# S5 output-matrix (C) setup: duplicated load, full-width transposes over four PSUM banks, and four-step evacuation

A Trainium2 kernel in raw Bass, reviewed for correctness before it was run.

## The reference

~~~python
import math
import jax, jax.numpy as jnp
from jax import lax
import numpy as np
D_MODEL = 2048
BATCH = 1
SEQ = 256
DEPTH = 2
S5_WIDTH = D_MODEL // 2
S5_GROUP = 16
S5_GROUPS = S5_WIDTH // S5_GROUP
S5_STATE = 64
DA_HEADS = 8
DA_HEAD_DIM = 64
DA_V_DIM = 2 * DA_HEAD_DIM
DA_WIDTH = DA_HEADS * DA_V_DIM
E_IN = 2 * S5_WIDTH + 4 * DA_WIDTH
E_OUT = S5_WIDTH + DA_WIDTH
FOX_HEADS = 16
FOX_HEAD_DIM = D_MODEL // FOX_HEADS
FOX_WIDTH = FOX_HEADS * FOX_HEAD_DIM
O_IN = 4 * FOX_WIDTH + FOX_HEADS
Q_BLOCK = 128
N_EVEN = (DEPTH + 1) // 2
N_ODD = DEPTH // 2
EPS = 1e-6
kernel_name = "hybrid_s5_diffattn_fox_block"
def _rms(x, g):
    xf = x.astype(jnp.float32)
    r = lax.rsqrt(jnp.mean(xf * xf, axis=-1, keepdims=True) + EPS)
    return (xf * r * g.astype(jnp.float32)).astype(x.dtype)
def _alibi_slopes(n):
    return np.array([2.0 ** (-8.0 * (h + 1) / n) for h in range(n)], dtype=np.float32)
def _block_sweep(block_fn, seq):
    nb = seq // Q_BLOCK
    out = lax.map(block_fn, jnp.arange(nb))
    nbk, bsz, h, qb, dv = out.shape
    return out.transpose(1, 0, 3, 2, 4).reshape(bsz, seq, h * dv)
def _complex_linear_combine(e1, e2):
    a1r, a1i, b1r, b1i = e1
    a2r, a2i, b2r, b2i = e2
    ar = a1r * a2r - a1i * a2i
    ai = a1r * a2i + a1i * a2r
    br = a2r * b1r - a2i * b1i + b2r
    bi = a2r * b1i + a2i * b1r + b2i
    return (ar, ai, br, bi)
def _s5_mixer(u, lam_re, lam_im, log_dt, b_re, b_im, c_re, c_im, d, w_glu, b_glu):
    bsz, seq, _ = u.shape
    f32 = jnp.float32
    uf = u.astype(f32).reshape(bsz, seq, S5_GROUPS, S5_GROUP)
    dt = jnp.exp(log_dt.astype(f32))[:, None]
    lr = lam_re.astype(f32)
    li = lam_im.astype(f32)
    mag = jnp.exp(lr * dt)
    ar = mag * jnp.cos(li * dt)
    ai = mag * jnp.sin(li * dt)
    den = lr * lr + li * li
    nr = ar - 1.0
    ni = ai
    kr = (nr * lr + ni * li) / den
    ki = (ni * lr - nr * li) / den
    br = b_re.astype(f32)
    bi = b_im.astype(f32)
    bbr = kr[..., None] * br - ki[..., None] * bi
    bbi = kr[..., None] * bi + ki[..., None] * br
    xr = jnp.einsum('blgh,gph->blgp', uf, bbr)
    xi = jnp.einsum('blgh,gph->blgp', uf, bbi)
    a_r = jnp.broadcast_to(ar, (1, seq, S5_GROUPS, S5_STATE))
    a_i = jnp.broadcast_to(ai, (1, seq, S5_GROUPS, S5_STATE))
    _, _, hr, hi = lax.associative_scan(_complex_linear_combine, (a_r, a_i, xr, xi), axis=1)
    y = (jnp.einsum('blgp,ghp->blgh', hr, c_re.astype(f32))
         - jnp.einsum('blgp,ghp->blgh', hi, c_im.astype(f32)))
    y = y.reshape(bsz, seq, S5_WIDTH) + d.astype(f32) * u.astype(f32)
    y = jax.nn.gelu(y)
    y = y * jax.nn.sigmoid(y @ w_glu.astype(f32) + b_glu.astype(f32))
    return y.astype(u.dtype)
def _diff_attention(q, k, v, q_gain, k_gain, lq1, lk1, lq2, lk2, out_gain, lambda_init):
    bsz, seq = q.shape[:2]
    q = _rms(q.reshape(bsz, seq, DA_HEADS, 2, DA_HEAD_DIM), q_gain.reshape(2, DA_HEAD_DIM))
    k = _rms(k.reshape(bsz, seq, DA_HEADS, 2, DA_HEAD_DIM), k_gain.reshape(2, DA_HEAD_DIM))
    q = q.transpose(0, 2, 3, 1, 4)
    k = k.transpose(0, 2, 3, 1, 4)
    v = v.reshape(bsz, seq, DA_HEADS, DA_V_DIM).transpose(0, 2, 1, 3)
    f32 = jnp.float32
    lam = (jnp.exp(jnp.sum(lq1.astype(f32) * lk1.astype(f32)))
           - jnp.exp(jnp.sum(lq2.astype(f32) * lk2.astype(f32))) + lambda_init)
    slopes = jnp.asarray(_alibi_slopes(DA_HEADS))[:, None, None, None]
    scale = DA_HEAD_DIM ** -0.5
    kpos = jnp.arange(seq)
    def blk(i):
        start = i * Q_BLOCK
        qb = lax.dynamic_slice_in_dim(q, start, Q_BLOCK, axis=3)
        s = jnp.einsum('bhcqd,bhckd->bhcqk', qb, k).astype(f32) * scale
        dist = (start + jnp.arange(Q_BLOCK))[:, None] - kpos[None, :]
        s = s - slopes * dist.astype(f32)
        s = jnp.where(dist >= 0, s, -jnp.inf)
        p = jax.nn.softmax(s, axis=-1)
        p = p[:, :, 0] - lam * p[:, :, 1]
        return jnp.einsum('bhqk,bhkd->bhqd', p.astype(v.dtype), v)
    o = _block_sweep(blk, seq).reshape(bsz, seq, DA_HEADS, DA_V_DIM)
    o = _rms(o, out_gain) * (1.0 - lambda_init)
    return o.reshape(bsz, seq, DA_WIDTH)
def _forgetting_attention(q, k, v, f_logit, b_f, q_gain, k_gain):
    bsz, seq = q.shape[:2]
    f32 = jnp.float32
    q = _rms(q.reshape(bsz, seq, FOX_HEADS, FOX_HEAD_DIM), q_gain).transpose(0, 2, 1, 3)
    k = _rms(k.reshape(bsz, seq, FOX_HEADS, FOX_HEAD_DIM), k_gain).transpose(0, 2, 1, 3)
    v = v.reshape(bsz, seq, FOX_HEADS, FOX_HEAD_DIM).transpose(0, 2, 1, 3)
    logf = jax.nn.log_sigmoid(f_logit.astype(f32) + b_f.astype(f32))
    c = jnp.cumsum(logf, axis=1).transpose(0, 2, 1)
    scale = FOX_HEAD_DIM ** -0.5
    kpos = jnp.arange(seq)
    def blk(i):
        start = i * Q_BLOCK
        qb = lax.dynamic_slice_in_dim(q, start, Q_BLOCK, axis=2)
        cq = lax.dynamic_slice_in_dim(c, start, Q_BLOCK, axis=2)
        s = jnp.einsum('bhqd,bhkd->bhqk', qb, k).astype(f32) * scale
        s = s + cq[..., :, None] - c[..., None, :]
        causal = (start + jnp.arange(Q_BLOCK))[:, None] >= kpos[None, :]
        s = jnp.where(causal, s, -jnp.inf)
        p = jax.nn.softmax(s, axis=-1)
        return jnp.einsum('bhqk,bhkd->bhqd', p.astype(v.dtype), v)
    return _block_sweep(blk, seq)
def setup_inputs(seed: int = 0) -> dict:
    key = jax.random.key(seed)
    ks = iter(jax.random.split(key, 40))
    f32 = jnp.float32
    def nrm(shape, scale):
        return jax.random.normal(next(ks), shape, f32) * scale
    ne, no, g, p, gs = N_EVEN, N_ODD, S5_GROUPS, S5_STATE, S5_GROUP
    x = nrm((BATCH, SEQ, D_MODEL), 1.0)
    e_norm = 1.0 + nrm((ne, D_MODEL), 0.02)
    e_w_in = nrm((ne, D_MODEL, E_IN), D_MODEL ** -0.5)
    e_w_out = nrm((ne, E_OUT, D_MODEL), E_OUT ** -0.5)
    n_idx = jnp.arange(p, dtype=f32)
    s5_lambda_re = -0.5 + nrm((ne, g, p), 0.01)
    s5_lambda_im = math.pi * n_idx + nrm((ne, g, p), 0.01)
    s5_log_dt = jax.random.uniform(next(ks), (ne, g), f32, math.log(1e-3), math.log(1e-1))
    s5_b_re = nrm((ne, g, p, gs), (2.0 * gs) ** -0.5)
    s5_b_im = nrm((ne, g, p, gs), (2.0 * gs) ** -0.5)
    s5_c_re = nrm((ne, g, gs, p), (2.0 * p) ** -0.5)
    s5_c_im = nrm((ne, g, gs, p), (2.0 * p) ** -0.5)
    s5_d = nrm((ne, S5_WIDTH), 1.0)
    s5_w_glu = nrm((ne, S5_WIDTH, S5_WIDTH), S5_WIDTH ** -0.5)
    s5_b_glu = nrm((ne, S5_WIDTH), 0.01)
    da_q_norm = 1.0 + nrm((ne, DA_V_DIM), 0.02)
    da_k_norm = 1.0 + nrm((ne, DA_V_DIM), 0.02)
    da_lambda_q1 = nrm((ne, DA_HEAD_DIM), 0.1)
    da_lambda_k1 = nrm((ne, DA_HEAD_DIM), 0.1)
    da_lambda_q2 = nrm((ne, DA_HEAD_DIM), 0.1)
    da_lambda_k2 = nrm((ne, DA_HEAD_DIM), 0.1)
    da_out_norm = 1.0 + nrm((ne, DA_V_DIM), 0.02)
    o_norm = 1.0 + nrm((no, D_MODEL), 0.02)
    o_w_in = nrm((no, D_MODEL, O_IN), D_MODEL ** -0.5)
    o_b_f = jax.random.uniform(next(ks), (no, FOX_HEADS), f32, 1.0, 6.0)
    o_w_out = nrm((no, FOX_WIDTH, D_MODEL), FOX_WIDTH ** -0.5)
    fox_q_norm = 1.0 + nrm((no, FOX_HEAD_DIM), 0.02)
    fox_k_norm = 1.0 + nrm((no, FOX_HEAD_DIM), 0.02)
    return {
        "x": x, "e_norm": e_norm, "e_w_in": e_w_in, "e_w_out": e_w_out,
        "s5_lambda_re": s5_lambda_re, "s5_lambda_im": s5_lambda_im, "s5_log_dt": s5_log_dt,
        "s5_b_re": s5_b_re, "s5_b_im": s5_b_im, "s5_c_re": s5_c_re, "s5_c_im": s5_c_im,
        "s5_d": s5_d, "s5_w_glu": s5_w_glu, "s5_b_glu": s5_b_glu,
        "da_q_norm": da_q_norm, "da_k_norm": da_k_norm,
        "da_lambda_q1": da_lambda_q1, "da_lambda_k1": da_lambda_k1,
        "da_lambda_q2": da_lambda_q2, "da_lambda_k2": da_lambda_k2, "da_out_norm": da_out_norm,
        "o_norm": o_norm, "o_w_in": o_w_in, "o_b_f": o_b_f, "o_w_out": o_w_out,
        "fox_q_norm": fox_q_norm, "fox_k_norm": fox_k_norm,
    }
def reference(x, e_norm, e_w_in, e_w_out, s5_lambda_re, s5_lambda_im, s5_log_dt,
              s5_b_re, s5_b_im, s5_c_re, s5_c_im, s5_d, s5_w_glu, s5_b_glu,
              da_q_norm, da_k_norm, da_lambda_q1, da_lambda_k1, da_lambda_q2, da_lambda_k2,
              da_out_norm, o_norm, o_w_in, o_b_f, o_w_out, fox_q_norm, fox_k_norm):
    e_splits = [S5_WIDTH, 2 * S5_WIDTH, 2 * S5_WIDTH + DA_WIDTH,
                2 * S5_WIDTH + 2 * DA_WIDTH, 2 * S5_WIDTH + 3 * DA_WIDTH]
    o_splits = [FOX_WIDTH, 2 * FOX_WIDTH, 3 * FOX_WIDTH, 4 * FOX_WIDTH]
    for layer in range(DEPTH):
        j = layer // 2
        if layer % 2 == 0:
            h = _rms(x, e_norm[j])
            proj = h @ e_w_in[j]
            u, z_s5, q, k, v, z_da = jnp.split(proj, e_splits, axis=-1)
            y_s5 = _s5_mixer(u, s5_lambda_re[j], s5_lambda_im[j], s5_log_dt[j],
                             s5_b_re[j], s5_b_im[j], s5_c_re[j], s5_c_im[j],
                             s5_d[j], s5_w_glu[j], s5_b_glu[j]) * jax.nn.silu(z_s5)
            lambda_init = 0.8 - 0.6 * math.exp(-0.3 * layer)
            y_da = _diff_attention(q, k, v, da_q_norm[j], da_k_norm[j],
                                   da_lambda_q1[j], da_lambda_k1[j],
                                   da_lambda_q2[j], da_lambda_k2[j],
                                   da_out_norm[j], lambda_init) * jax.nn.silu(z_da)
            x = x + jnp.concatenate([y_s5, y_da], axis=-1) @ e_w_out[j]
        else:
            h = _rms(x, o_norm[j])
            proj = h @ o_w_in[j]
            q, k, v, z, f_logit = jnp.split(proj, o_splits, axis=-1)
            y = _forgetting_attention(q, k, v, f_logit, o_b_f[j],
                                      fox_q_norm[j], fox_k_norm[j]) * jax.nn.silu(z)
            x = x + y @ o_w_out[j]
    return x
_drawn_inputs = setup_inputs
def setup_inputs(seed=0):
    import zlib
    import numpy as np
    out = dict(_drawn_inputs(seed))
    spreads = {}
    factors = {'e_norm': 4.084,
     's5_lambda_re': 64.0,
     's5_lambda_im': 55.184,
     's5_log_dt': 55.688,
     's5_b_re': 64.0,
     's5_b_im': 64.0,
     's5_c_re': 64.0,
     's5_c_im': 64.0,
     's5_b_glu': 8.0,
     'da_q_norm': 8.0,
     'da_k_norm': 8.0,
     'da_out_norm': 8.0,
     'o_norm': 8.0,
     'fox_q_norm': 8.0,
     'fox_k_norm': 8.0}
    for name, (base, spread) in spreads.items():
        noise = np.random.default_rng([zlib.crc32(name.encode()), seed]).standard_normal(out[name].shape)
        drawn = base * np.exp(spread * noise) if base else spread * noise
        out[name] = __import__('jax').numpy.asarray(drawn.astype(out[name].dtype))
    for name, factor in factors.items():
        out[name] = (out[name] * factor).astype(out[name].dtype)
    return out
~~~

## The kernel before

This version passed the check below.

Parts that the change does not touch are left out, as marked.

~~~python
from contextlib import ExitStack
import math
import numpy as np
import concourse.bass as bass
from concourse import mybir
F32 = mybir.dt.float32
F32R = mybir.dt.float32r
I32 = mybir.dt.int32
ALU = mybir.AluOpType
ACT = mybir.ActivationFunctionType
AX = mybir.AxisListType
P = 128
T = 256
NT = T // P
D = 2048
KT = D // P
CW = 512
UK = 2
UNITS = KT // UK
RING = 4
LEAD, TLEAD = 3, 2
S5W = 1024
CT = S5W // P
GP = 32
HOP = 4
NCH = T // HOP
TB = 8
TH = TB // 2
DA_PAIRS = 4
FOX_GROUPS = 4
FOX_HEADS = 4
FOX_UNITS = 4 * UNITS
HD = 128
EPS = 1e-6
FAR = 1e30
MAGIC = 1.5 * 2.0 ** 23
TWO_PI = 2.0 * math.pi
PI_A = 6.28125
PI_B = float(np.float32(round((TWO_PI - PI_A) * 2.0 ** 17) / 2.0 ** 17))
PI_C = float(np.float32(TWO_PI - PI_A - PI_B))
SIN_SCALE = 6.283185
CH_S5 = 0
CH_DA = CH_S5 + 2
CH_Z = CH_DA + 2 * DA_PAIRS
CH_GLU = CH_Z + 2
CH_OUT0 = CH_GLU + 1
CH_FOX = CH_OUT0 + D // CW
CH_OUT1 = CH_FOX + 4 * FOX_GROUPS
CH_END = CH_OUT1 + D // CW
FREE_DA = 1
FREE_Z = FREE_DA + DA_PAIRS
FREE_FOX = FREE_Z + 1
FREE_OUT1 = FREE_FOX + 2 * FOX_GROUPS
SCR, CON = 13192, 2246
LAMBDA_INIT = 0.8 - 0.6 * math.exp(-0.3 * 0)
FOX_LINKS, FOX_POOL_LINKS = 12, 4
TAB_SLOT, FAR_SLOT, BA_SLOT = [-2, -2], [-6, -1], [-11, -2]
T_SLOT = [0, 0, 0, 0]
NEAR_SLOT, HOLD_SLOT, SKIP_SLOT = [0, 4], 4, -9
X_SLOT, YN_SLOT, Y_SLOT = [3, 6], 7, [9, 9]
IN_SLOT, OUT_SLOT = [4, 8], [5, 8]
PAD_SLOT = [-4, 1]
GELU_SLOT, HIGH_SLOT = [10, 11, 11, 13], 14
QKT_SLOT = [-3, -3]
SC_SLOT = [-1, 0, 2, 3]
MIX_SLOT = [2, 5]
PT_SLOT = [4, 6]
PV_SLOT = [5, 7]
YT_SLOT = [10, 11]
V_SLOT, SILU_SLOT = 4, 5
SQUARE_SLOT, SUM_SLOT, NORM_SLOT = [9, 10], [8, 10], [10, 13]
FOX_QKT = {20: 0, 22: 1, 24: 2, 26: 3}
FOX_SC = {21: 0, 23: 1, 25: 2, 27: 3}
FOX_EXP = {22: 0, 24: 1, 26: 2, 28: 3}
FOX_PT = {29: 0, 31: 1}
LATE_PV = {1: 0, 3: 1, 5: 2, 6: 3}
LATE_PT = {2: 2, 4: 3}
LATE_YT = {3: 0, 5: 1, 7: 2, 8: 3}
# ... lines 79 to 100 left out
def build(nc, d, out_dram):
    ctx = ExitStack()
    with ctx:
        def sb(name, shape, dt=F32):
            return ctx.enter_context(nc.sbuf_tensor(name, shape, dt))
        def sem(name):
            return ctx.enter_context(nc.semaphore(name))
# ... lines 108 to 112 left out
        with nc.sbuf_tensor("early", [P, 4, CT * T], F32) as early:
# ... lines 114 to 198 left out
        nks = carve("scr", T)
        sel = carve("scr", 16)
        c_sb = carve("scr", NT, 16)
        ls = carve("scr", NT, 16)
        lsa = carve("scr", NT, 16)
        used["scr"] = main0
        glu_s = carve("scr", CT, T)
        used["scr"] = 0
        rows_e = carve("scr", P, parts=16)
        rows = carve("scr", P, parts=37)
        lamr_r = carve("scr", P, parts=GP)
        lami_r = carve("scr", P, parts=GP)
        ldt_r = carve("scr", 2, 64, parts=GP)
        ldt_in = carve("scr", 2, parts=GP)
        b_n = carve("scr", 2, GP, 16)
        c_n = carve("scr", 2, CT, 64)
        prm = [carve("scr", GP) for _ in range(20)]
        iot = carve("scr", 5 * P)
        junk = uz[:, 0:CT, :].rearrange("p a t -> p (a t)")
        assert used["scr"] <= main0
        used["scr"] = main0
        flat = carve("scr", main1 - main0)
        tab_t = [x.rearrange("p r n -> p (r n)").rearrange("p (i c) -> p i c", i=TB) for x in prod]
        bt = [flat[:, 4096 + 512 * k:4608 + 512 * k].rearrange("p (a h) -> p a h", a=GP) for k in range(2)]
        ca_t, *cc = [flat[:, at:at + 640].rearrange("p (i k h) -> p i k h", i=TB, k=5) for at in (3072, 3840, 4480)]
        ba_t = [x.rearrange("p r n -> p (r n)").rearrange("p (i s h) -> p i s h", i=TB, s=HOP) for x in prod]
        phc = carve("scr", 4, GP + 2)
        with nc.sbuf_tensor("mg", [P, TB, NCH], F32) as mg:
            pass
        wf2 = sb("wf2", [P, KT, 32], F32R)
        nck = wf2.rearrange("p a b -> p (a b)").rearrange("p (h t) -> p h t", h=2)
# ... lines 230 to 240 left out
        bank = [ctx.enter_context(nc.psum_tensor(f"bank{i}", [P, CW], F32)) for i in range(8)]
# ... lines 242 to 301 left out
        def _(sp):
            def load(c, j, src):
                dst = raw[:, j % RING, :]
                if isinstance(c, int) and (c, j) == (0, 0):
                    sp.dma_start(dst[:, 0:CW], src[:, 0, :]).then_inc(raw_half, 16)
                    sp.dma_start(dst[:, CW:2 * CW], src[:, 1, :]).then_inc(raw_in[0], 32)
                elif len(src.shape) == 3:
                    sp.dma_start(dst.rearrange("p (k n) -> p k n", k=src.shape[1]), src).then_inc(raw_in[j % RING], 32)
                else:
                    dst = dst.rearrange("p (k b n) -> p k b n", k=UK, b=2)
                    for k in range(UK):
                        sp.dma_start(dst[:, k, :, :], src[:, k, :, :]).then_inc(raw_in[j % RING], 16)
            def chunk(c, cols, rot_kt=0):
                for j in range(UNITS):
# ... lines 316 to 358 left out
        def _(pe):
# ... lines 360 to 380 left out
            def cols_unit(c, j, right, kt_of, banks, nk, width, late=False):
# ... lines 382 to 384 left out
                for a in range(nk):
# ... lines 386 to 392 left out
                    for n in range(width // P):
# ... lines 394 to 397 left out
                        w_hi, w_lo = wh[:, j % RING, at:at + P], wl[:, j % RING, at:at + P]
                        nc.tensor.matmul(o, w_hi, rh[:, kt, :], start=first and n % 2 == 0, stop=False, skip_group_check=True)
                        nc.tensor.matmul(o, w_hi, rl[:, kt, :], start=False, stop=False, skip_group_check=True)
                        mm = nc.tensor.matmul(o, w_lo, rh[:, kt, :], start=False, stop=last, skip_group_check=True)
                        if late and last and n == 3:
                            mm.then_inc(glu_half, 1)
                mm.then_inc(unit_used, 1)
            def chunk_start(pair, free):
                pe.wait_ge(acc_free[pair], free + 1)
            def qk_turn(a, h):
                if h == 0:
                    pe.wait_ge(qk_ready, 2 * a + 2)
                n = head_no(a, h)
                if a:
                    if h:
                        pe.wait_ge(x_read, 2 * a)
                    else:
                        pe.wait_ge(yt_lo, n)
                o = (trb, yb)[h]
                for b in range(2):
                    for t in range(NT):
                        at = b * T + h * HD
                        mm = nc.tensor.transpose(o[:, b * T + t * P:b * T + (t + 1) * P],
                                                 qk[:, t, at:at + HD], ident)
                mm.then_inc(qkt_ps, 1)
            def scores(a, h, comp):
                k = 2 * h + comp
                n = score_no(a, k)
                if comp == 0:
                    pe.wait_ge(qkt_sb, head_no(a, h) + 1)
                if k:
                    pe.wait_ge(sc_max, n)
                else:
                    pe.wait_ge(yt_lo, head_no(a, 0) + 1)
                for o, t, w in ((0, 1, T), (T, 0, P)):
                    mm = nc.tensor.matmul(scb[:, o:o + w], s_sb[:, 2 * h + comp, t * P:(t + 1) * P],
                                          qkt[:, h, 1, 0:w], start=True, stop=True)
                mm.then_inc(sc_ps, 1)
            def p_turn(a, h):
# ... lines 437 to 513 left out
            def fox_values(i, h):
# ... lines 515 to 521 left out
                nc.tensor.matmul(yb[:, P:2 * P], w[:, 0:P], v[0], start=True, stop=False)
                nc.tensor.matmul(yb[:, P:2 * P], w[:, P:2 * P], v[1], start=False, stop=True).then_inc(pv_ps, 1)
            def fox_y_turn(i, h):
                pe.wait_ge(y_ready, fox_no(i, h) + 2)
                pe.wait_ge(yt_lo, fox_no(i, h) + 1)
                for t in range(NT):
                    mm = nc.tensor.transpose(xb[:, t * P:(t + 1) * P], y_o[:, h % 2, t, :], ident)
                mm.then_inc(yt_ps, 1)
            def fox_early(i, s):
                if s in FOX_QKT:
                    fox_qk_turn(i, FOX_QKT[s])
                if s in FOX_SC:
                    fox_scores(i, FOX_SC[s])
                if s in FOX_PT:
                    fox_p_turn(i, FOX_PT[s])
            def fox_late(i, s, at_pv, at_pt, at_yt):
                if s in at_yt:
                    fox_y_turn(i, at_yt[s])
                if s in at_pv:
                    fox_values(i, at_pv[s])
                if s in at_pt:
                    fox_p_turn(i, at_pt[s])
            def s5_turn(i, k):
                if k == 0:
                    pe.wait_ge(ba_done, i + 1)
                    pe.wait_ge(bc_c, 2)
                    if i:
                        pe.wait_ge(gelu_done, HOP * i)
                elif k == 1:
                    pe.wait_ge(qkt_sb, head_no(i, 1) + 1)
                    if i:
                        pe.wait_ge(x_read, 2 * i)
                else:
                    pe.wait_ge(xin_sb, 4 * i + (k - 1))
                o = (xb, yb)[k % 2]
                for e in range(2):
                    for r in range(2):
                        at = (2 * e + r) * P
                        mm = nc.tensor.transpose(o[:, at:at + P], ba[:, r, 2 * k + e, :], ident)
                mm.then_inc(t_ps, 1)
            def s5_near(i, h):
# ... lines 563 to 623 left out
            pe.wait_ge(rows_in, 16)
            nc.tensor.transpose(xb[:, 0:16], rows_e, ident[0:16, 0:16]).then_inc(prm_ps, 1)
            def tiles(b):
                pe.wait_ge(x_in[b], 16)
                if b >= 2:
                    pe.wait_ge(tile_lo, 2 * (b - 1))
                for e in range(2):
                    for t in range(NT):
                        kt = 2 * b + e
                        mm = nc.tensor.transpose(bank[4 + b % 2][:, e * T + t * P:e * T + (t + 1) * P],
                                                 res[:, t, kt * P:(kt + 1) * P], ident)
                mm.then_inc(tile_ps, 1)
            def parameters():
                pe.wait_ge(par_in, 16 * 12)
                pe.wait_ge(prm_ld, 1)
                nc.tensor.transpose(xb[:, 64:96], lamr_r, ident[0:GP, 0:GP])
                nc.tensor.transpose(xb[:, 96:128], lami_r, ident[0:GP, 0:GP])
                nc.tensor.transpose(xb[:, 160:197], rows, ident[0:37, 0:37])
                pe.wait_ge(prm_rows, 1)
                nc.tensor.transpose(xb[:, 128:160], ldt_r.rearrange("p a b -> p (a b)"), ident[0:GP, 0:GP])\
                    .then_inc(prm_ps, 1)
            def c_turn(k):
                if k == 0:
                    pe.wait_ge(s5_in, 16 * 4)
                    pe.wait_ge(prm_ang, 1)
                    pe.wait_ge(rbc_done, 1)
                of = ident.rearrange("p (q g h) -> p g q h", q=4, g=2)
                for g in range(2):
                    for a in range(CT // 2 * (k % 2), CT // 2 * (k % 2 + 1)):
                        mm = nc.tensor.matmul(bank[4 + k // 2][64 * g:64 * g + 64, 64 * a:64 * a + 64],
                                              c_n[:, k // 2, a, :], of[:, g], start=True, stop=True)
                mm.then_inc(c_ps_in, 1)
            def warm(n):
                for k in range(n):
                    nc.tensor.transpose(yb[:, 0:P], ident, ident)
            for b in range(TLEAD):
                tiles(b)
                if b == 0:
                    warm(6)
            for c in range(2):
                chunk_start(c, 0)
                for j in range(UNITS):
                    if c == 0:
                        pe.wait_ge(tile_lo, UK * (j + 1))
                    cols_unit(CH_S5 + c, j, (xh, xl), lambda a: UK * j + a, acc[c], UK, CW)
                    if c == 0 and j + TLEAD < UNITS:
                        tiles(j + TLEAD)
                    if c == 1 and j == 1:
                        pe.wait_ge(diag_done, 1)
                        nc.tensor.matmul(yb[:, 0:T], ones, rbc, start=True, stop=True).then_inc(rbc_ps, 1)
                    if c == 1 and j == 2:
                        parameters()
# ... lines 676 to 714 left out
            for n in range(4):
                if n:
                    pe.wait_ge(glu_sig, CT)
                if n == 3:
                    pe.wait_ge(x1_done, 4)
# ... lines 720 to 793 left out
        def split_hi(act, c, j):
# ... lines 795 to 797 left out
            act.wait_ge(unit_used, c * UNITS + (j - RING + 2)) if not (isinstance(c, int) and c * UNITS + j < RING) else None
            nc.scalar.activation(wh[:, j % RING, :], raw[:, j % RING, :], ACT.Copy).then_inc(hi_done, 1)
        def split_lo(dve, c, j):
            if j >= UNITS:
# ... lines 802 to 806 left out
        def _(act):
            link = act_link.inc
            def bc(src, n):
                return src.rearrange("(a n) -> a n", a=1).to_broadcast([P, n])
            act.dma_start(rows_e, d["e_norm"][0].rearrange("(a n) -> a n", n=P)).then_inc(rows_in, 16)
            small = [(rows[at:at + n, :], d[name][0].rearrange("(a n) -> a n", n=P), par_in) for at, name, n in
                     ((0, "o_norm", 16), (16, "s5_d", 8), (24, "s5_b_glu", 8), (32, "da_q_norm", 1),
                      (33, "da_k_norm", 1), (34, "fox_q_norm", 1), (35, "fox_k_norm", 1), (36, "da_out_norm", 1))]
            small += [(lamr_r, d["s5_lambda_re"][0].rearrange("(a b) p -> a (b p)", b=2), par_in),
                      (lami_r, d["s5_lambda_im"][0].rearrange("(a b) p -> a (b p)", b=2), par_in),
                      (ldt_in, d["s5_log_dt"][0].rearrange("(a b) -> a b", b=2), par_in),
                      (bf, bc(d["o_b_f"][0], 16), par_in)]
            matrices = [(b_n[:, at, :, :], d[name][0].rearrange("(a b) p h -> (b p) a h", b=2), s5_in)
                      for at, name in ((0, "s5_b_re"), (1, "s5_b_im"))]
            small += [(lamv[:, k, :], bc(d[name][0], 64), bc_in) for k, name in
                      enumerate(("da_lambda_q1", "da_lambda_k1", "da_lambda_q2", "da_lambda_k2"))]
            matrices += [(c_n[:, at, :, :], d[name][0].rearrange("(a b) h p -> (b h) a p", b=8), s5_in)
                      for at, name in ((0, "s5_c_re"), (1, "s5_c_im"))]
            def tiles_up(b):
                act.wait_ge(tile_ps, b + 1)
                for e in range(2):
                    kt = 2 * b + e
                    nc.scalar.activation(xh[:, kt, :], bank[4 + b % 2][:, e * T:(e + 1) * T],
                                         ACT.Copy, scale=e_col[:, kt:kt + 1]).then_inc(tile_hi, 1)
            def squares(t):
                nc.scalar.activation(junk, res[:, t, :], ACT.Square, accum_out=ssq[:, t:t + 1]).then_inc(ssq_done, 1)
                act.wait_ge(ssq_done, t + 1)
            act.wait_ge(prm_ps, 1)
            nc.scalar.activation(e_col, xb[:, 0:16], ACT.Copy).then_inc(prm_ld, 1)
            act.wait_ge(prm_ld, 1)
            tiles_up(0)
            act.wait_ge(raw_half, 16)
            nc.scalar.activation(wh[:, 0, 0:CW], raw[:, 0, 0:CW], ACT.Copy).then_inc(hi_half, 1)
            act.wait_ge(raw_in[0], 32)
            nc.scalar.activation(wh[:, 0, CW:2 * CW], raw[:, 0, CW:2 * CW], ACT.Copy).then_inc(hi_done, 1)
            tiles_up(1)
            for j in range(1, LEAD):
                split_hi(act, 0, j)
            def chunk_tokens(half, k):
                act.wait_ge(acc_free[half], 2)
                s, q = k // 4, k % 4
                src = uz[32 * q:32 * q + 32, 4 * half:4 * half + 4, :].rearrange("p k (c s) -> p k c s", s=HOP)
                dst = u4[32 * s:32 * s + 32, 16 * half:16 * half + 16, :].rearrange("p (k q) c -> p k q c", q=4)
                ins = nc.scalar.activation(dst[:, :, q, :], src[:, :, :, HOP - 1 - s], ACT.Copy)
                if k == 15:
                    ins.then_inc(u4_done, 1)
            def c_out(r):
                act.wait_ge(c_ps_in, 2 * r + 2)
                nc.scalar.activation(bc_all[:, :, 2 + r, :], bank[4 + r][:, :].rearrange("p (b n) -> p b n", b=DA_PAIRS),
                                     ACT.Copy, scale=1.0 if r == 0 else -1.0).then_inc(bc_c, 1)
            def table(k):
                half = slice(TB * k, TB * k + TB)
                act.wait_ge(tab_ang, k + 1)
                nc.scalar.activation(cos_t[:, half, :], sin_t[:, half, :], ACT.Abs).then_inc(tab_abs, 1)
                nc.scalar.activation(sin_t[:, half, :], sin_t[:, half, :], ACT.Sin, scale=SIN_SCALE)
                act.wait_ge(tab_abs, k + 1)
                nc.scalar.activation(cos_t[:, half, :], cos_t[:, half, :], ACT.Sin, scale=-SIN_SCALE, bias=half_pi)\
                    .then_inc(tab_done, 1)
            def s5_turned(i, k):
                act.wait_ge(t_ps, 4 * i + (k + 1))
                if k == 0:
                    act.wait_ge(x_ps, 2 * i)
                nc.scalar.activation(xin[:, 2 * k:2 * k + 2, :, :].rearrange("p i r n -> p (i r n)"), (xb, yb)[k % 2][:, :],
                                     ACT.Copy).then_inc(xin_sb, 1)
            def s5_near(i, h):
                act.wait_ge(near_ps, 2 * i + (h + 1))
                if h == 0:
                    act.wait_ge(y_ps, i) if i else act.wait_ge(zeros, 2)
                    act.wait_ge(group_done, 1)
                src = (xb, yb)[h][0:32, 0:256].rearrange("p (i k c) -> p i k c", i=TH, k=HOP)
                for s in range(HOP):
                    dst = near[32 * s:32 * s + 32, TH * h:TH * h + TH, :].rearrange("p i (k g c) -> p i k g c", k=HOP, g=2)
                    for g in range(2):
                        ins = nc.scalar.activation(dst[:, :, HOP - 1 - s:HOP, g, :], src[:, :, 0:s + 1, :], ACT.Copy,
                                                   scale=of_group[0:32, g:g + 1])
                ins.then_inc(near_sb, 1)
# ... lines 883 to 899 left out
            def s5_high(i):
                act.wait_ge(gelu_done, HOP * i + HOP)
                nc.scalar.activation(yh[:, 2 * i:2 * i + 2, :], uz[:, 2 * i:2 * i + 2, :], ACT.Copy).then_inc(s5_hi, 1)
            def s5(n, s):
                for i in range(DA_PAIRS):
# ... lines 905 to 920 left out
            def params(c, j):
                if (c, j) == (1, 3):
                    act.wait_ge(prm_ps, 2)
                    nc.scalar.activation(colp[:, 16:53], xb[:, 160:197], ACT.Copy).then_inc(prm_ld, 1)
                if (c, j) == (1, 5):
                    act.wait_ge(prm_ang, 1)
                    nc.scalar.activation(prm[3], prm[2], ACT.Exp).then_inc(prm_exp, 1)
                if (c, j) == (1, 6):
# ... lines 929 to 933 left out
                    act.wait_ge(prm_ang, 3)
                    nc.scalar.activation(prm[11], prm[10], ACT.Sin, scale=SIN_SCALE).then_inc(prm_trig, 1)
                    nc.scalar.activation(prm[13], prm[10], ACT.Abs).then_inc(prm_trig, 1)
                    act.wait_ge(prm_trig, 2)
                    nc.scalar.activation(prm[12], prm[13], ACT.Sin, scale=-SIN_SCALE, bias=half_pi).then_inc(prm_trig, 1)
            for c in range(2):
                for j in range(UNITS):
# ... lines 941 to 943 left out
                    if c == 0:
                        for dst, src, arrived in small[2 * j:2 * j + 2]:
                            act.dma_start(dst, src).then_inc(arrived, 16)
                        if 5 <= j < 5 + NT:
                            squares(j - 5)
                    else:
                        if j % 2 == 0:
                            dst, src, arrived = matrices[j // 2]
                            act.dma_start(dst, src).then_inc(arrived, 16)
                        params(c, j)
                        if j >= 3:
                            for k in (2 * j - 6, 2 * j - 5):
                                chunk_tokens(k // 16, k % 16)
            def setup(s):
                for k in (10 + 2 * s, 11 + 2 * s) if s < 6 else (16 + s,):
                    chunk_tokens(k // 16, k % 16)
                if s in (6, 8):
                    c_out((s - 6) // 2)
            def gate():
                act.wait_ge(acc_free[1], FREE_FOX + 1)
                nc.scalar.activation(uz[:, CT:2 * CT, :], uz[:, CT:2 * CT, :], ACT.Silu).then_inc(silu_done, 1)
            def qk_out(i):
                act.wait_ge(unit_used, i * (2 * UNITS) + (UNITS * (CH_DA + 1) + 1))
                if not (isinstance(i, int) and i == 0):
                    act.wait_ge(qkt_ps, i * 2)
                nc.scalar.activation(qk[:, 0, :], acc[0][0][:, :], ACT.Copy, scale=r_tok[:, 0:1])
                nc.scalar.activation(qk[:, 1, :], acc[0][1][:, :], ACT.Copy, scale=r_tok[:, 1:2]).then_inc(acc_free[0], 1)
            def qk_square(i, t):
                first = isinstance(i, int) and i == 0
                act.wait_ge(acc_free[0], i + (FREE_DA + 2))
                if t or not first:
                    act.wait_ge(qk_ss, i * NT + t)
                if t == 0 and not first:
# ... lines 977 to 979 left out
            def v_out_of(i):
# ... lines 981 to 983 left out
                for t in range(NT):
                    ins = nc.scalar.activation(vz[:, t, 0:T], acc[1][t][:, 0:T], ACT.Copy, scale=r_tok[:, t:t + 1])
                ins.then_inc(v_out, 1)
            def z_out(i):
# ... lines 988 to 991 left out
            def qkt_out(a, h):
                act.wait_ge(qkt_ps, head_no(a, h) + 1)
                o = (trb, yb)[h]
                for c in range(2):
                    nc.scalar.activation(s_sb[:, 2 * h + c, 0:T], o[:, 0:T], ACT.Copy, scale=g_half[:, c:c + 1])
                nc.scalar.activation(qkt[:, h, 1, :], o[:, T:2 * T], ACT.Copy, scale=g_qk[0][:, 1:2]).then_inc(qkt_sb, 1)
            def exps(a, k):
                act.wait_ge(sc_max, score_no(a, k) + 1)
# ... lines 1000 to 1004 left out
            def pt_out(a, h):
                n = head_no(a, h)
                act.wait_ge(pt_ps, n + 1)
                nc.scalar.activation(p_t[:, h, :], trb[:, 0:3 * P], ACT.Copy).then_inc(pt_sb, 1)
            def out_squares(a, h):
                act.wait_ge(pv_ps, head_no(a, h) + 1)
# ... lines 1011 to 1014 left out
            def yt_out(a, h):
# ... lines 1016 to 1018 left out
                nc.scalar.activation(yh[:, bass.ds(kt, 1), :], (trb, scb)[h][:, 0:T].rearrange("p (a t) -> p a t", a=1), ACT.Copy,
                                     scale=g_dao).then_inc(yt_hi, 1)
            def attention(a, s):
                for h in range(2):
# ... lines 1023 to 1074 left out
            def fox_cols(i, h):
# ... lines 1076 to 1078 left out
                nc.scalar.activation(cq[:, 2 * (h % 2):2 * (h % 2) + 2].rearrange("p (a b) -> p a b", b=1),
                                     c_sb[:, :, bass.ds(place(act, FOX_HEADS * i + h), 1)], ACT.Copy).then_inc(fox_cq, 1)
            def fox_qkt_out(i, h):
                act.wait_ge(qkt_ps, fox_no(i, h) + 1)
# ... lines 1083 to 1096 left out
            def fox_pt_out(i, h):
                act.wait_ge(pt_ps, fox_no(i, h) + 1)
                act.wait_ge(pv_ps, fox_no(i, h) - 1)
                nc.scalar.activation(p_t[:, h % 2, :], trb[:, 0:3 * P], ACT.Copy).then_inc(pt_sb, 1)
            def fox_yt_out(i, h):
                act.wait_ge(yt_ps, fox_no(i, h) + 1)
# ... lines 1103 to 1139 left out
            def glu_up(n):
                act.wait_ge(glu_y, n + 1)
                nc.scalar.activation(yh[:, n, :], uz[:, n, :], ACT.Copy).then_inc(glu_hi, 1)
            nc.scalar.activation(junk2, half_pi, ACT.Sigmoid)
            for n in range(CT):
# ... lines 1145 to 1150 left out
            def x1_up(n):
                for e in range(4):
# ... lines 1153 to 1155 left out
                    nc.scalar.activation(xh[:, kt, :], bank[4 + 2 * (n % 2) + e // 2][:, e % 2 * T:(e % 2 + 1) * T],
                                         ACT.Copy, scale=o_col[:, kt:kt + 1]).then_inc(x1_hi, 1)
            def x1_keep(n):
                for t in range(NT):
# ... lines 1160 to 1173 left out
            def side(s):
                if s == 0:
                    x1_up(3)
                if s == 2:
                    act.wait_ge(wf_in, 16)
                    nc.scalar.activation(wf2[:, :, 0:16], wf, ACT.Copy).then_inc(wf_hi, 1)
                if s == 8:
                    act.wait_ge(f_ps, 1)
                    nc.scalar.activation(f_sb, yb[0:32, 0:T], ACT.Copy).then_inc(f_sbuf, 1)
                if s == 10:
                    act.wait_ge(f_z, 1)
                    nc.scalar.activation(lsa, ls, ACT.Abs).then_inc(f_abs, 1)
                    act.wait_ge(f_abs, 1)
                    nc.scalar.activation(lsa, lsa, ACT.Exp, scale=-1.0).then_inc(f_abs, 1)
                if s == 11:
                    act.wait_ge(f_exp1, 1)
                    nc.scalar.activation(lsa, lsa, ACT.Ln).then_inc(f_ln, 1)
                if s == 13:
                    act.wait_ge(c_ps, 1)
                    nc.scalar.activation(c_sb, yb[:, 64:96].rearrange("p (a b) -> p a b", a=2), ACT.Copy).then_inc(c_done, 1)
                    nc.scalar.mul(nct, yb[0:16, 128:384], -1.0).then_inc(c_done, 1)
            for s in range(FOX_UNITS):
# ... lines 1196 to 1216 left out
        def _(dve):
# ... lines 1218 to 1299 left out
                v.memset(pr[:, 0, :], 1.0)
                v.memset(pi[:, 0, :], 0.0)
                for k in (1, 2):
                    r, i = pr[:, k, :], pi[:, k, :]
                    v.tensor_tensor(t1, r, r, ALU.mult)
                    v.tensor_tensor(t2, i, i, ALU.mult)
                    link(v.scalar_tensor_tensor(out=pi[:, 2 * k, :], in0=r, scalar=2.0, in1=i, op0=ALU.mult, op1=ALU.mult))
                    link(v.tensor_tensor(pr[:, 2 * k, :], t1, t2, ALU.subtract))
                v.tensor_tensor(t1, pr[:, 1, :], pr[:, 2, :], ALU.mult)
                v.tensor_tensor(t2, pi[:, 1, :], pi[:, 2, :], ALU.mult)
                v.tensor_tensor(n, pr[:, 1, :], pi[:, 2, :], ALU.mult)
                link(v.tensor_tensor(a, pi[:, 1, :], pr[:, 2, :], ALU.mult))
                v.tensor_tensor(pr[:, 3, :], t1, t2, ALU.subtract)
                link(v.tensor_tensor(pi[:, 3, :], n, a, ALU.add))
            def b_blocks():
                dve.wait_ge(s5_in, 16 * 4)
                def wide(x):
                    return x.rearrange("p (a b) -> p a b", b=1).to_broadcast([P, GP, 16])
                br, bi = b_n[:, 0, :, :], b_n[:, 1, :, :]
                for f, (y, z), op in ((0, (br, bi), ALU.subtract), (1, (bi, br), ALU.add)):
                    v.tensor_tensor(bt[0], y, wide(kr), ALU.mult)
                    link(v.tensor_tensor(bt[1], z, wide(ki), ALU.mult))
                    link(v.tensor_tensor(bc_all[:, :, f, :], *(x.rearrange("p (b i) h -> p b (i h)", b=DA_PAIRS) for x in bt), op))
                v.memset(junk1[:, 0:1], 0.0).then_inc(bc_b, 1)
            def gains():
                dve.wait_ge(bc_in, 16 * 4)
                dve.wait_ge(prm_ld, 2)
                v.tensor_scalar(g_qk[0][:, 0:1], g_qk[0][:, 0:1], 64 ** -0.5, None, ALU.mult)
                v.tensor_scalar(g_qk[1][:, 0:1], g_qk[1][:, 0:1], float(HD) ** -0.5, None, ALU.mult)
                v.tensor_reduce(ident16, ident.rearrange("p (a h) -> p h a", h=16), AX.X, ALU.add)
                link(v.tensor_reduce(quarter, ident.rearrange("p (a h) -> p a h", h=16), AX.X, ALU.add))
                v.tensor_reduce(of_group, quarter.rearrange("p (q g) -> p g q", g=2), AX.X, ALU.add).then_inc(group_done, 1)
                link(v.memset(g_half, 0.0))
                for c in range(2):
                    rows_of = slice(64 * c, 64 * c + 64)
                    v.tensor_copy(g_half[rows_of, c:c + 1], g_qk[0][rows_of, 0:1])
                v.tensor_scalar(g_dao, g_dao, 1.0 - LAMBDA_INIT, None, ALU.mult).then_inc(slopes, 1)
# ... lines 1337 to 1345 left out
            def angles(k, part):
                batch = slice(TB * k, TB * k + TB)
                every = steps.rearrange("p (i c) -> p i c", i=1).to_broadcast([P, TB, NCH])
                def wide(x):
                    return x[:, batch].rearrange("p (i c) -> p i c", c=1).to_broadcast([P, TB, NCH])
                (hi, lo), near_, w = tab_t, cos_t[:, batch, :], sin_t[:, batch, :]
                if part == 0:
                    if k == 0:
                        dve.wait_ge(steps_done, 1)
                    v.tensor_tensor(near_, every, wide(ph_all), ALU.mult)
                    v.tensor_tensor(hi, every, wide(ph_hi), ALU.mult)
                    link(v.tensor_tensor(lo, every, wide(ph_lo), ALU.mult))
                else:
                    link(v.tensor_scalar(near_, near_, MAGIC, None, ALU.add))
                    link(v.scalar_tensor_tensor(out=w, in0=near_, scalar=-MAGIC, in1=hi, op0=ALU.add, op1=ALU.subtract))
                    link(v.tensor_tensor(w, lo, w, ALU.subtract))
                    v.tensor_scalar(w, w, 0.5, -0.5, ALU.min, ALU.max).then_inc(tab_ang, 1)
            def s5_far(i, r):
                if r == 0 and i:
                    dve.wait_ge(y_ps, i)
                if r == 0 and not i:
                    dve.wait_ge(bc_c, 2)
                    dve.wait_ge(zeros, 2)
                a_ = slice(TB * i, TB * i + TB)
                def times(o, f, k):
                    x = bc_all[:, i, 2 + f, :].rearrange("p (i k h) -> p i k h", k=1, h=16).to_broadcast([P, TB, 5, 16])
                    y = pw[:, k, :, a_].rearrange("p k (i h) -> p i k h", h=1).to_broadcast([P, TB, 5, 16])
                    return v.tensor_tensor(o, x, y, ALU.mult)
                times(cc[r], r, 0)
                link(times(ca_t, 1 - r, 1))
                flat_of = "p i k h -> p (i k h)"
                v.tensor_tensor(cc[r].rearrange(flat_of), cc[r].rearrange(flat_of), ca_t.rearrange(flat_of),
                                ALU.subtract if r else ALU.add).then_inc(cc_done, 1)
                dve.wait_ge(cc_done, 2 * i + (r + 1))
            def s5_hold(i):
                x = mag_all[:, TB * i:TB * i + TB].rearrange("p (i c) -> p i c", c=1).to_broadcast([P, TB, NCH])
                y = later.rearrange("p (i c) -> p i c", i=1).to_broadcast([P, TB, NCH])
                link(v.tensor_tensor(mg[:, :, :], x, y, ALU.mult))
            def s5_powers(i, r):
                a_ = slice(TB * i, TB * i + TB)
                def times(o, f, k):
                    x = bc_all[:, i, f, :].rearrange("p (i s h) -> p i s h", s=1, h=16).to_broadcast([P, TB, HOP, 16])
                    y = pw[:, k, 0:HOP, a_].rearrange("p s (i h) -> p i s h", h=1).to_broadcast([P, TB, HOP, 16])
                    return v.tensor_tensor(o, x, y, ALU.mult)
# ... lines 1390 to 1507 left out
            def score_in(a, k):
# ... lines 1509 to 1511 left out
                v.tensor_reduce(nmax[:, 2 * k:2 * k + 1], s_sb[:, k, T:T + P], AX.X, ALU.max, negate=True)
                v.tensor_reduce(nmax[:, 2 * k + 1:2 * k + 2], s_sb[:, k, 0:T], AX.X, ALU.max, negate=True).then_inc(sc_max, 1)
            def combine(a, h):
                dve.wait_ge(p_exp, score_no(a, 2 * h + 1) + 1)
# ... lines 1516 to 1585 left out
            def fox_score_in(i, h):
# ... lines 1587 to 1595 left out
                v.tensor_reduce(nmax[:, 2 * h:2 * h + 1], s_sb[:, h, T:T + P], AX.X, ALU.max, negate=True)
                v.tensor_reduce(nmax[:, 2 * h + 1:2 * h + 2], s_sb[:, h, 0:T], AX.X, ALU.max, negate=True).then_inc(sc_max, 1)
            def fox_head_out(i, h):
                dve.wait_ge(pv_ps, fox_no(i, h) + 1)
# ... lines 1600 to 1638 left out
            def glu_mul(n):
                if n == 0:
                    dve.wait_ge(silu_done, 1)
                dve.wait_ge(glu_sig, n + 1)
                v.tensor_tensor(glu_s[:, n, :], glu_s[:, n, :], uz[:, CT + n, :], ALU.mult).then_inc(glu_y0, 1)
                dve.wait_ge(glu_y0, n + 1)
                v.tensor_tensor(uz[:, n, :], uz[:, n, :], glu_s[:, n, :], ALU.mult).then_inc(glu_y, 1)
# ... lines 1646 to 1816 left out
_INS = ["x", "e_norm", "e_w_in", "e_w_out", "s5_lambda_re", "s5_lambda_im", "s5_log_dt", "s5_b_re", "s5_b_im",
# ... lines 1818 to 1820 left out
def kernel(**inputs):
# ... lines 1822 to 1827 left out
    for name in _INS:
        a = _np.ascontiguousarray(inputs[name])
        arrays[f"in_{name}"] = a
        args[name] = nc.dram_tensor(f"in_{name}", a.shape, _mybir.dt.from_np(a.dtype), kind="ExternalInput").ap()
    out = nc.dram_tensor("out_dram", (1, T, D), F32, kind="ExternalOutput").ap()
# ... lines 1833 to 1836 left out
~~~

## The change

The change brings the S5 C matrices into their state-major layout with plain 128x128 transposes instead of matmuls against selected identity columns. Each C tile is loaded twice side by side in `c_n`, so that one transpose puts the 64 states on both partition halves. Each of the four turns gets its own bank, and ScalarE copies the even and odd groups out of the matching halves in four steps. The waits on `s5_in` and `bc_c` rise to the new numbers of loads and copies.

~~~diff
--- before.py
+++ after.py
@@ -210,9 +210,9 @@
         lami_r = carve("scr", P, parts=GP)
         ldt_r = carve("scr", 2, 64, parts=GP)
         ldt_in = carve("scr", 2, parts=GP)
         b_n = carve("scr", 2, GP, 16)
-        c_n = carve("scr", 2, CT, 64)
+        c_n = carve("scr", 2, CT, 2 * 64).rearrange("p r a (g n) -> p r a g n", g=2)
         prm = [carve("scr", GP) for _ in range(20)]
         iot = carve("scr", 5 * P)
         junk = uz[:, 0:CT, :].rearrange("p a t -> p (a t)")
         assert used["scr"] <= main0
@@ -412,8 +412,10 @@
                     if h:
                         pe.wait_ge(x_read, 2 * a)
                     else:
                         pe.wait_ge(yt_lo, n)
+                else:
+                    pe.wait_ge(bc_c, 4)
                 o = (trb, yb)[h]
                 for b in range(2):
                     for t in range(NT):
                         at = b * T + h * HD
@@ -543,9 +545,9 @@
                     fox_p_turn(i, at_pt[s])
             def s5_turn(i, k):
                 if k == 0:
                     pe.wait_ge(ba_done, i + 1)
-                    pe.wait_ge(bc_c, 2)
+                    pe.wait_ge(bc_c, 4)
                     if i:
                         pe.wait_ge(gelu_done, HOP * i)
                 elif k == 1:
                     pe.wait_ge(qkt_sb, head_no(i, 1) + 1)
@@ -643,16 +645,15 @@
                 nc.tensor.transpose(xb[:, 128:160], ldt_r.rearrange("p a b -> p (a b)"), ident[0:GP, 0:GP])\
                     .then_inc(prm_ps, 1)
             def c_turn(k):
                 if k == 0:
-                    pe.wait_ge(s5_in, 16 * 4)
+                    pe.wait_ge(s5_in, 16 * 6)
                     pe.wait_ge(prm_ang, 1)
                     pe.wait_ge(rbc_done, 1)
-                of = ident.rearrange("p (q g h) -> p g q h", q=4, g=2)
-                for g in range(2):
-                    for a in range(CT // 2 * (k % 2), CT // 2 * (k % 2 + 1)):
-                        mm = nc.tensor.matmul(bank[4 + k // 2][64 * g:64 * g + 64, 64 * a:64 * a + 64],
-                                              c_n[:, k // 2, a, :], of[:, g], start=True, stop=True)
+                for e in range(CT // 2):
+                    a = CT // 2 * (k % 2) + e
+                    mm = nc.tensor.transpose(bank[4 + k][:, e * P:(e + 1) * P],
+                                             c_n[:, k // 2, a, :, :].rearrange("p g n -> p (g n)"), ident)
                 mm.then_inc(c_ps_in, 1)
             def warm(n):
                 for k in range(n):
                     nc.tensor.transpose(yb[:, 0:P], ident, ident)
@@ -819,10 +820,10 @@
             matrices = [(b_n[:, at, :, :], d[name][0].rearrange("(a b) p h -> (b p) a h", b=2), s5_in)
                       for at, name in ((0, "s5_b_re"), (1, "s5_b_im"))]
             small += [(lamv[:, k, :], bc(d[name][0], 64), bc_in) for k, name in
                       enumerate(("da_lambda_q1", "da_lambda_k1", "da_lambda_q2", "da_lambda_k2"))]
-            matrices += [(c_n[:, at, :, :], d[name][0].rearrange("(a b) h p -> (b h) a p", b=8), s5_in)
-                      for at, name in ((0, "s5_c_re"), (1, "s5_c_im"))]
+            matrices += [(c_n[:, at, :, g, :], d[name][0].rearrange("(a b) h p -> (b h) a p", b=8), s5_in)
+                      for at, name in ((0, "s5_c_re"), (1, "s5_c_im")) for g in range(2)]
             def tiles_up(b):
                 act.wait_ge(tile_ps, b + 1)
                 for e in range(2):
                     kt = 2 * b + e
@@ -849,12 +850,16 @@
                 dst = u4[32 * s:32 * s + 32, 16 * half:16 * half + 16, :].rearrange("p (k q) c -> p k q c", q=4)
                 ins = nc.scalar.activation(dst[:, :, q, :], src[:, :, :, HOP - 1 - s], ACT.Copy)
                 if k == 15:
                     ins.then_inc(u4_done, 1)
-            def c_out(r):
-                act.wait_ge(c_ps_in, 2 * r + 2)
-                nc.scalar.activation(bc_all[:, :, 2 + r, :], bank[4 + r][:, :].rearrange("p (b n) -> p b n", b=DA_PAIRS),
-                                     ACT.Copy, scale=1.0 if r == 0 else -1.0).then_inc(bc_c, 1)
+            def c_out(k):
+                act.wait_ge(c_ps_in, k + 1)
+                for g in range(2):
+                    at = slice(64 * g, 64 * g + 64)
+                    src = bank[4 + k][at, :].rearrange("p (b i g h) -> p b i g h", b=2, g=2, h=16)[:, :, :, g, :]
+                    dst = bc_all[at, 2 * (k % 2):2 * (k % 2) + 2, 2 + k // 2, :].rearrange("p b (i h) -> p b i h", h=16)
+                    ins = nc.scalar.activation(dst, src, ACT.Copy, scale=1.0 if k < 2 else -1.0)
+                ins.then_inc(bc_c, 1)
             def table(k):
                 half = slice(TB * k, TB * k + TB)
                 act.wait_ge(tab_ang, k + 1)
                 nc.scalar.activation(cos_t[:, half, :], sin_t[:, half, :], ACT.Abs).then_inc(tab_abs, 1)
@@ -956,10 +961,10 @@
                                 chunk_tokens(k // 16, k % 16)
             def setup(s):
                 for k in (10 + 2 * s, 11 + 2 * s) if s < 6 else (16 + s,):
                     chunk_tokens(k // 16, k % 16)
-                if s in (6, 8):
-                    c_out((s - 6) // 2)
+                if 5 <= s < 9:
+                    c_out(s - 5)
             def gate():
                 act.wait_ge(acc_free[1], FREE_FOX + 1)
                 nc.scalar.activation(uz[:, CT:2 * CT, :], uz[:, CT:2 * CT, :], ACT.Silu).then_inc(silu_done, 1)
             def qk_out(i):
@@ -1311,9 +1316,9 @@
                 link(v.tensor_tensor(a, pi[:, 1, :], pr[:, 2, :], ALU.mult))
                 v.tensor_tensor(pr[:, 3, :], t1, t2, ALU.subtract)
                 link(v.tensor_tensor(pi[:, 3, :], n, a, ALU.add))
             def b_blocks():
-                dve.wait_ge(s5_in, 16 * 4)
+                dve.wait_ge(s5_in, 16 * 6)
                 def wide(x):
                     return x.rearrange("p (a b) -> p a b", b=1).to_broadcast([P, GP, 16])
                 br, bi = b_n[:, 0, :, :], b_n[:, 1, :, :]
                 for f, (y, z), op in ((0, (br, bi), ALU.subtract), (1, (bi, br), ALU.add)):
@@ -1363,9 +1368,9 @@
             def s5_far(i, r):
                 if r == 0 and i:
                     dve.wait_ge(y_ps, i)
                 if r == 0 and not i:
-                    dve.wait_ge(bc_c, 2)
+                    dve.wait_ge(bc_c, 4)
                     dve.wait_ge(zeros, 2)
                 a_ = slice(TB * i, TB * i + TB)
                 def times(o, f, k):
                     x = bc_all[:, i, 2 + f, :].rearrange("p (i k h) -> p i k h", k=1, h=16).to_broadcast([P, TB, 5, 16])
~~~

## The check

The check is the build for the chip, then a run in the instruction-level simulator with its race detector on. The run must end, and the outputs must be finite and agree with the reference within bounds. The ways it can end:

A. it passes
B. a data race: two accesses to the same memory (SBUF, PSUM or DRAM) that nothing orders, a PSUM bank conflict among them
C. a semaphore race: a wait that different increments can meet, or an increment or clear that is not ordered with a wait and can change what the wait sees
D. deadlock or hang: instructions wait on each other for ever, whether the build finds the cycle, the simulator stops, or the run times out
E. NaN or inf turns up in an output or on the way
F. wrong values: finite, but they differ from the reference by more than the check allows
G. a read of memory that was never written or still holds another tile's data, or an access out of bounds
H. the build refuses the kernel: no space, an operand or instruction that the hardware rules do not allow, or a check of the builder such as low-precision accumulation
I. the chip stops the program with an error

## The review, before the run

**DMA count against `s5_in`: the least trusted place.** `matrices` starts with two `b_n` entries. The change appends `for at, name in (...) for g in range(2)`, which is four entries, so the list now holds six. Both consumers were raised to match: `pe.wait_ge(s5_in, 16 * 6)` in `c_turn` and `dve.wait_ge(s5_in, 16 * 6)` in `b_blocks`. Each needs 96.

The issuing loop is unchanged. In the `c == 1` branch it reads `if j % 2 == 0:` and then `dst, src, arrived = matrices[j // 2]`, for `j in range(UNITS)`. `UNITS = KT // UK = 16 // 2 = 8`, so j takes 0, 2, 4 and 6, and the indices are 0, 1, 2 and 3.

The loads issued are `s5_b_re`, `s5_b_im`, `s5_c_re` with g=0 and `s5_c_re` with g=1. Entries 4 and 5, both copies of `s5_c_im`, are never issued. `s5_in` ends at 4 × 16 = 64.

`setup`, shown whole, issues no DMA. The lines left out are common to both versions. The old list had exactly four entries and this loop drained all of them, so hidden code that handles a fifth entry is improbable.

The consequence is that PE stops in `c_turn(0)`, DVE stops in `b_blocks`, and ScalarE stops at `act.wait_ge(c_ps_in, k + 1)` in `c_out(0)`. The weight ring then starves because PE no longer raises `unit_used`. Nothing can raise `s5_in` further.

The `small` list is fine: 8 + 4 + 4 = 16 entries, taken two at a time over eight units.

**Other semaphores.**
- `c_ps_in`: four turns give four increments, and `c_out(k)` waits for k+1.
- `bc_c`: `setup` calls `c_out(s - 5)` for s = 5..8, so it gets four increments. The three waits for 4 (`qk_turn`, `s5_turn`, `s5_far`) match.
- The last `c_out` stays at s=8, as before, so ordering against later ScalarE work is no weaker.

**Banks.** The turns now write `bank[4 + k]`, which is banks 4 to 7. Two of these are probably `xb` and `yb`, since tiles and parameters use 4/5 and `xb` side by side. `c_turn(0)` waits for `prm_ang` and `rbc_done`, which cover the parameter reads and the `rbc` broadcast. Later overwrites by `qk_turn(0, h)` are held by the new `pe.wait_ge(bc_c, 4)`. `s5_turn(0, 0)` waits for the same value. This looks sound.

**Space.** `c_n` grows from 1024 to 2048 words, so the setup block becomes 640 + 2 + 1024 + 2048 + 640 + 640 = 4994 words, up from 3970. `assert used["scr"] <= main0` must hold. `phc` takes 136 words and `flat` needs at least 5120. If `phc` ends the 13192-word area, main0 can be as large as 7936, so the assert probably holds. `prm` and `iot` move up by 1024 words. A new overlap with an early-written buffer such as `u4` cannot be excluded from the lines shown, which leaves a small race chance.

**Layout.** Transposed column e·128 + q·32 + g·16 + h lies in tile a = 4(k%2) + e. The view `(b i g h)` gives pair 2(k%2) + e//2 and i = 4(e%2) + q. The old code gave pair a//2 and i = 4(a%2) + q, which is the same. Partition halves 64g..64g+63 hold the same states because of the duplicate. The sign scale uses k < 2, hence r=0, correctly.

**Shapes.** The transposes are 128x128 fp32, and four of them fill one 2 KiB bank, within the one-bank limit in the Trainium skill's page "PSUM — Partial Sum Buffer". The copies have three free dimensions. The DMA destination `c_n[:, at, :, g, :]` is [128, 8, 64] with 64-word runs.

**Uninitialised reads.** The `s5_c_im` half of `c_n` would be NaN if read. The wait for 96 stops PE before any such read, so the hang comes first.

Chances: A 5, B 3, C 1, D 84, E 1, F 1, G 2, H 3, I 0.

Forecast: D

## The result

The version deadlocked.

~~~text
DeadlockException: Deadlock detected!
simulate(): machine quiescent with 31 timeline(s) still parked — deadlock:
  core 0 I-120: parked on SemWait { wait: SyncWait { sync_type: semaphore, id: 109, ant_name: Some("lo_done"), wait_mode: sem_ge_imm, wait_value: Some(23), wait_reg: None }, receive_overhead_ns: 0 }
  core 0 I-1336: parked on SemWait { wait: SyncWait { sync_type: semaphore, id: 124, ant_name: Some("s5_in"), wait_mode: sem_ge_imm, wait_value: Some(96), wait_reg: None }, receive_overhead_ns: 12 }
  core 0 I-5647: parked on SemWait { wait: SyncWait { sync_type: semaphore, id: 143, ant_name: Some("c_ps_in"), wait_mode: sem_ge_imm, wait_value: Some(1), wait_reg: None }, receive_overhead_ns: 8 }
  core 0 I-5648: parked on DeviceAcquire { device: Engine { engine: Activation, component: WAIT_STAGE }, role: OTHER, parts: DeviceParts { mask: 65535, mode: 0 } }
  core 0 I-5650: parked on DeviceAcquire { device: Engine { engine: Activation, component: WAIT_STAGE }, role: OTHER, parts: DeviceParts { mask: 65535, mode: 0 } }
  core 0 I-7446: parked on SemWait { wait: SyncWait { sync_type: semaphore, id: 124, ant_name: Some("s5_in"), wait_mode: sem_ge_imm, wait_value: Some(96), wait_reg: None }, receive_overhead_ns: 7 }
  core 0 I-7447: parked on DeviceAcquire { device: Engine { engine: DVE, component: WAIT_STAGE }, role: OTHER, parts: DeviceParts { mask: 65535, mode: 0 } }
  core 0 I-7449: parked on DeviceAcquire { device: Engine { engine: DVE, component: WAIT_STAGE }, role: OTHER, parts: DeviceParts { mask: 65535, mode: 0 } }
  core 0 I-7451: parked on DeviceAcquire { device: Engine { engine: DVE, component: WAIT_STAGE }, role: OTHER, parts: DeviceParts { mask: 65535, mode: 0 } }
  core 0 I-7452: parked on DeviceAcquire { device: Engine { engine: DVE, component: WAIT_STAGE }, role: OTHER, parts: DeviceParts { mask: 65535, mode: 0 } }
  core 0 I-7454: parked on DeviceAcquire { device: Engine { engine: DVE, component: WAIT_STAGE }, role: OTHER, parts: DeviceParts { mask: 65535, mode: 0 } }
  core 0 I-7456: parked on DeviceAcquire { device: Engine { engine: DVE, component: WAIT_STAGE }, role: OTHER, parts: DeviceParts { mask: 65535, mode: 0 } }
  core 0 I-7458: parked on DeviceAcquire { device: Engine { engine: DVE, component: WAIT_STAGE }, role: OTHER, parts: DeviceParts { mask: 65535, mode: 0 } }
  core 0 I-7460: parked on DeviceAcquire { device: Engine { engine: DVE, component: WAIT_STAGE }, role: OTHER, parts: DeviceParts { mask: 65535, mode: 0 } }
  core 0 I-7466: parked on DeviceAcqu
~~~

## The repair

A later version passed the same check. Against the failing version:

~~~diff
--- before.py
+++ after.py
@@ -946,20 +946,20 @@
                     if c == 0 and j + TLEAD < UNITS:
                         tiles_up(j + TLEAD)
                     split_hi(act, c, j + LEAD)
                     if c == 0:
                         for dst, src, arrived in small[2 * j:2 * j + 2]:
                             act.dma_start(dst, src).then_inc(arrived, 16)
                         if 5 <= j < 5 + NT:
                             squares(j - 5)
                     else:
-                        if j % 2 == 0:
-                            dst, src, arrived = matrices[j // 2]
+                        if j < 6:
+                            dst, src, arrived = matrices[j]
                             act.dma_start(dst, src).then_inc(arrived, 16)
                         params(c, j)
                         if j >= 3:
                             for k in (2 * j - 6, 2 * j - 5):
                                 chunk_tokens(k // 16, k % 16)
             def setup(s):
                 for k in (10 + 2 * s, 11 + 2 * s) if s < 6 else (16 + s,):
                     chunk_tokens(k // 16, k % 16)
                 if 5 <= s < 9:
~~~

## Why

The fault is a wait raised to a count that the unchanged issuing loop does not reach.

**Arithmetic.** The change rewrites the C entries of `matrices` with `for g in range(2)`. The list grows from two B loads and two C loads to two B loads and four C loads. Each load raises `s5_in` by 16. Both consumers are raised to match six loads: `pe.wait_ge(s5_in, 16 * 6)` in `c_turn` and `dve.wait_ge(s5_in, 16 * 6)` in `b_blocks`. Each needs 96.

The issuer is ScalarE's unit loop, in its `c == 1` branch: `if j % 2 == 0:` and then `dst, src, arrived = matrices[j // 2]`. `UNITS` is 8, so `j` is 0, 2, 4 and 6 and the indices are 0 to 3. Four loads give 64. Entries 4 and 5, the two copies of `s5_c_im`, are never issued. Before the change, four entries and a wait for 64 fitted this loop exactly.

**Order.** In the ScalarE program the unit loop stands before `setup`, so `c_out(0)`, called from `setup(5)`, comes after all issuing. The message has I-5647 parked on `c_ps_in` at 1, which is the wait in `c_out(0)`. By then ScalarE has left the loop, and its four loads depend on nothing later.

The increment of `c_ps_in` comes from PE at the end of a `c_turn`. `c_turn(0)` begins with the wait for 96, which fits I-1336. I-7446 is the other wait for 96. The DVE entries queued right after it point to `b_blocks`.

PE and DVE therefore wait for two loads that no instruction starts, and ScalarE waits for PE. The root is a missing producer rather than a cycle. I-120, parked on `lo_done` at 23, fits weight splitting that stopped with DVE, but the lines that raise and wait on `lo_done` are left out.

**The repair.** `if j < 6:` with `dst, src, arrived = matrices[j]` issues entries 0 to 5, one per unit. Six loads raise `s5_in` to 96, and both halves of `c_n` are filled. This is a cure: the missing transfers now happen, and the waits keep their values.

Lowering the two waits to 64 instead would let PE transpose `c_n[:, 1]`, which nothing had loaded (not run).

The rest of the change had no part in the hang and stands untouched in the version that passed: the larger `c_n`, the full-width transposes into `bank[4 + k]`, the four-step `c_out`, and the `bc_c` waits for 4.

**Not settled.** The message is cut off, prints no current value of `s5_in`, and names an engine only on the queue entries. The call sites of `c_turn` and `b_blocks` are left out. The value 64 comes from counting the printed loop.

## On a chip

It would hang on a chip as well: the two loads are never issued, so the waits for 96 can never be met. This rests on the code's own counts, and on the Trainium skill's page "Debugging Trainium Hangs", which lists an unsatisfiable set of semaphore waits among the causes of a kernel hang.

## The review in hindsight

The review was right in letter and cause. The deciding step was to leave the diff and read the unchanged consumer of the list: "The issuing loop is unchanged", followed by listing j as 0, 2, 4 and 6, the indices 0 to 3, and 64 against 96. It also placed the stops at `c_turn(0)`, `b_blocks` and `c_out(0)`, and the three printed semaphore waits on `s5_in` and `c_ps_in` agree.

One consequence was described too narrowly. "The weight ring then starves because PE no longer raises `unit_used`" names only PE, while the message shows a wait on `lo_done`, which fits the stopped DVE.

The review left a small chance of an overlap from the moved `prm` and `iot`. The later version kept that layout and passed.

## What to carry to other kernels

When a change adds entries to a list of loads, find the loop that drains the list and count its trips and indices. A stride such as `matrices[j // 2]` under `j % 2 == 0` fixes how many entries ever run, and Python raises no error for entries that are never reached. Compare increments actually issued, not the length of the list, with every wait on that semaphore. If a wait asks for more than is issued and its consumer needs the missing data, issue the missing transfers rather than lower the wait.
